# A change to a kernel

A Trainium2 kernel in Tile for eight cores. Each change is traced through the code before it is run; then its result is given, and at the end why.

## The inputs

From the reference program:

~~~python
D_MODEL = 1024
BATCH = 1
SEQ = 256
DEPTH = 2
GRID_W = 64
CTX_LEN = 256
N_MIXERS = 2
EPS = 1e-6
HY_SHORT_K = 3
HY_EMB_BANDS = 16
HY_EMB_DIM = 1 + 2 * HY_EMB_BANDS
HY_FILTER_HIDDEN = 64
HY_INNER_MLPS = 2
HY_DECAY_TARGET = 1e-2
HY_FAST_DECAY_PCT = 0.3
HY_SLOW_DECAY_PCT = 1.5
MLA_HEADS = D_MODEL // 128
MLA_NOPE = 128
MLA_ROPE = 64
MLA_QK = MLA_NOPE + MLA_ROPE
MLA_V = 128
MLA_Q_LORA = 384
MLA_KV_LORA = 256
ROPE_BASE = 10000.0
Q_BLOCK = 128
SOFTMAX_SCALE = MLA_QK ** -0.5
N_EXPERTS = 16
N_GROUPS = 4
EXPERTS_PER_GROUP = N_EXPERTS // N_GROUPS
TOPK_GROUPS = 1
TOP_K = 2
D_EXPERT = 512
D_SHARED = 512
kernel_name = "hybrid_hyena_mla_grouped_moe_dit"
F32 = jnp.float32
~~~

The reference program's inputs, by name, type and shape, before any split over the cores:

~~~text
x: bfloat16 [1, 256, 1024]
c: bfloat16 [1, 1024]
ctx: bfloat16 [1, 256, 1024]
c_ctx: bfloat16 [1024]
ada_w: bfloat16 [2, 1024, 6144]
ada_b: bfloat16 [2, 6144]
norm_mix_g: bfloat16 [2, 1024]
norm_ffn_g: bfloat16 [2, 1024]
hy_in_w: bfloat16 [1, 1024, 3072]
hy_in_b: bfloat16 [1, 3072]
hy_conv_w: bfloat16 [1, 3, 3072]
hy_conv_b: bfloat16 [1, 3072]
hy_f_w1: bfloat16 [1, 33, 64]
hy_f_b1: bfloat16 [1, 64]
hy_f_w2: bfloat16 [1, 2, 64, 64]
hy_f_b2: bfloat16 [1, 2, 64]
hy_f_w3: bfloat16 [1, 64, 2048]
hy_sin_freq: bfloat16 [1, 64]
hy_f_bias: bfloat16 [1, 1024]
hy_out_w: bfloat16 [1, 1024, 1024]
hy_out_b: bfloat16 [1, 1024]
mla_wq_down: bfloat16 [1, 1024, 384]
mla_q_norm_g: bfloat16 [1, 384]
mla_wq_up: bfloat16 [1, 384, 1536]
mla_wkv_down: bfloat16 [1, 1024, 320]
mla_kv_norm_g: bfloat16 [1, 256]
mla_wkv_up: bfloat16 [1, 256, 2048]
mla_q_head_g: bfloat16 [1, 192]
mla_k_head_g: bfloat16 [1, 192]
mla_wo: bfloat16 [1, 1024, 1024]
router_w: bfloat16 [1024, 16]
router_bias: bfloat16 [16]
exp_w1: bfloat16 [2, 16, 1024, 512]
exp_w3: bfloat16 [2, 16, 1024, 512]
exp_w2: bfloat16 [2, 16, 512, 1024]
sh_w1: bfloat16 [2, 1024, 512]
sh_w3: bfloat16 [2, 1024, 512]
sh_w2: bfloat16 [2, 512, 1024]
~~~

## The kernel

This version passes the check below. Parts that the changes do not touch are left out, as marked.

~~~python
import math
import ml_dtypes
import numpy as np
import concourse.bass as bass
import concourse.tile as tile
from concourse import mybir
from concourse.kernels.custom_comms.mesh import (
    tile_mesh_allgather_device,
    tile_mesh_alltoall_device,
)
AF = mybir.ActivationFunctionType
ALU = mybir.AluOpType
AX = mybir.AxisListType
F32 = mybir.dt.float32
BF16 = mybir.dt.bfloat16
F16 = mybir.dt.float16
I32 = mybir.dt.int32
PSUM = bass.MemoryType.PSUM
ALL8 = ("core_a", "core_b", "hbm")
GROUPS = [list(range(8))]
EPS = 1e-6
OVERFLOW = True
D = 1024
L = 256
def input_shard_spec():
    return {
        "c": (None, ALL8),
        "c_ctx": (ALL8,),
        "ada_w": (None, ALL8, None),
        "exp_w1": (None, ALL8, None, None),
        "exp_w3": (None, ALL8, None, None),
        "exp_w2": (None, ALL8, None, None),
        "mla_wq_up": (None, None, ALL8),
        "mla_wkv_up": (None, None, ALL8),
    }
def _bf(a):
    return np.ascontiguousarray(a.astype(ml_dtypes.bfloat16))
def _constants():
# ... lines 39 to 75 left out
    pr = np.zeros((4, 4, 3))
    order = {(i, j): r for r, (i, j) in enumerate([(0, 1), (0, 2), (0, 3), (1, 2), (1, 3), (2, 3)])}
    for g in range(4):
        for i in range(4):
            for jj, j in enumerate([q for q in range(4) if q != i]):
                pr[g, i, jj] = 24 - (6 * g + order[min(i, j), max(i, j)])
    out["prio"] = np.ascontiguousarray(np.broadcast_to(pr.reshape(1, 48), (64, 48)).astype(np.float32))
    return out
def kernel(tc, ins, outs, dump=None):
    nc = tc.nc
    if dump is None:
        dump = lambda name, ap: None
    K = {k: nc.inline_tensor(v, name="cst_" + k) for k, v in _constants().items()}
    pid = nc.partition_id()
    ctxs = []
    def pool(name, bufs, space=None):
        cm = (
            tc.tile_pool(name=name, bufs=bufs, space=space)
            if space is not None
            else tc.tile_pool(name=name, bufs=bufs)
        )
        p = cm.__enter__()
        ctxs.append(cm)
        return p
    wp = pool("weights", 1)
    wk = pool("work", 2)
    pmm = pool("pmm", 4, PSUM)
    pbp = pool("pbp", 1, PSUM)
    ptr = pool("ptr", 2, PSUM)
    psm = pool("psm", 1, PSUM)
    ecm = tc.tile_pool(name="early", bufs=1)
    ep = ecm.__enter__()
    cur = [ep]
    PERSIST = {"adab", "vb", "ones", "modB", "gs_f0", "gs_m1", "gs_f1", "rwx", "rbx", "x1", "onesf", "epsb"}
    EARLY = {"ada0a", "vecA", "zt", "fw1", "fw2", "fw3", "decay", "dftf", "dfti", "inw", "ada0b", "ada1", "outw", "rw",
             "rbias", "xt_x0", "xt_x1", "xt_ctx0", "xt_ctx1"}
    def sb(shape, dt, name, tag=None):
        return (wp if name in PERSIST else cur[0]).tile(shape, dt, name=name, tag=tag or name)
    def mm(shape=(128, 512)):
        return pmm.tile(list(shape), F32, name="mm", tag="mm")
    def load(shape, dt, name, src, eng=None, p=None, tag=None):
        t = (p or (ep if name in EARLY else wp)).tile(shape, dt, name=name, tag=tag or name)
        (eng or nc.sync).dma_start(t[:], src)
        return t
    def gate(inst, after, why="exchange first"):
        tc.add_manual_dep(inst.ins, after.ins.name, mybir.DependencyInfo(mybir.DependencyClass.Sync, mybir.DependencyReason.DATA),
                          reason=why)
    def order(inst, after):
        tc.add_manual_dep(inst.ins, after.ins.name,
                          mybir.DependencyInfo(mybir.DependencyClass.NoSync, mybir.DependencyReason.SCHED_ONLY), reason="queue order")
    chain = []
    def paced(dst, src, depth=4):
        d = nc.sync.dma_start(dst, src)
        if len(chain) >= depth:
            gate(d, chain[-depth], "pace")
        chain.append(d)
        return d
    def rws(ap):
        return ap.flatten().rearrange("(r c) -> r c", c=128)
    my = bass.ds(pid * 128, 128)
    ccol = sb([128, 2], BF16, "ccol")
    nc.sync.dma_start(ccol[:, 0:1], ins["c"][0, :].unsqueeze(1))
    nc.sync.dma_start(ccol[:, 1:2], ins["c_ctx"][:].unsqueeze(1))
    def ada_chunk(n):
        t = ep.tile([128, 2048], BF16, name="ada", tag="ada", bufs=4)
        nc.sync.dma_start(t[:], ins["ada_w"][n // 3, :, (n % 3) * 2048 : (n % 3 + 1) * 2048])
        return t
    ada = [ada_chunk(0)]
    vec1 = ep.tile([128, 2, 128], BF16, name="vec1")
    nc.gpsimd.memset(vec1[:, 1, :], 0.0)
    rows = {}
    def vrow(t, base, name, n, src, cols=128, c0=0, eng=None):
        if c0 == 0:
            rows[name] = (base, vrow.next)
            vrow.next += n
        r = rows[name][1]
        (eng or nc.gpsimd).dma_start(t[r : r + n, c0 : c0 + cols], src)
    vrow.next = 0
    ident = load([128, 128], BF16, "ident", K["ident"][:, :], eng=nc.scalar)
    xt = ep.tile([128, 4, D], BF16, name="xt")
    for i in range(4):
        nc.sync.dma_start(xt[:, i, :], ins[("x", "ctx")[i // 2]][0, (i % 2) * 128 : (i % 2 + 1) * 128, :])
    zt = load([33, L], F32, "zt", K["zt"][:, :], eng=nc.scalar)
    fw1 = load([33, 64], BF16, "fw1", ins["hy_f_w1"][0], eng=nc.scalar)
    vrow.next = 0
    v1 = vec1[:, 1, :]
    vrow(v1, 128, "freq", 1, ins["hy_sin_freq"][0:1, :], cols=64)
    vrow(v1, 128, "b1", 1, ins["hy_f_b1"][0:1, :], cols=64)
    vrow(v1, 128, "b2", 2, ins["hy_f_b2"][0, :, :], cols=64)
    vrow.next = 0
    vrow(vec1[:, 0, :], 0, "adab", 96, rws(ins["ada_b"][:, :]))
    vrow(vec1[:, 0, :], 0, "nmix", 16, rws(ins["norm_mix_g"][:, :]))
    vrow.next = 4
    vrow(v1, 128, "inb", 3, ins["hy_in_b"][0, :].rearrange("(j c) -> j c", j=3)[:, my], eng=nc.sync)
    vrow(v1, 128, "cw", 9, ins["hy_conv_w"][0].flatten().rearrange("(q c) -> q c", q=9)[:, my], eng=nc.sync)
    vrow(v1, 128, "cb", 3, ins["hy_conv_b"][0, :].rearrange("(j c) -> j c", j=3)[:, my], eng=nc.sync)
    fw2 = load([64, 2, 64], BF16, "fw2", ins["hy_f_w2"][0].rearrange("m a b -> a m b"), eng=nc.gpsimd)
    inw = ep.tile([128, 8, 3, 128], BF16, name="inw", tag="inw")
    def load_inw(j):
        return nc.sync.dma_start(
            inw[:, :, j, :],
            ins["hy_in_w"][0, :, j * D : (j + 1) * D].rearrange("(k p) c -> p k c", p=128)[:, :, my],
        )
    ones = sb([128, 128], F16, "ones")
    nc.vector.memset(ones[:], 1.0)
    onesf = sb([128, 128], F32, "onesf")
    nc.vector.memset(onesf[:], 1.0)
    def rsqrt(dst, src, shape, scale, nm):
        c = 0.703952253
        x = wk.tile(shape, F32, name="rs_x" + nm, tag="rs_x")
        y = wk.tile(shape, F32, name="rs_y" + nm, tag="rs_y")
        t = wk.tile(shape, F32, name="rs_t" + nm, tag="rs_t")
        nc.vector.tensor_scalar(x[:], src, scale, EPS, ALU.mult, ALU.add)
        nc.vector.tensor_scalar(y[:].bitcast(I32), x[:].bitcast(I32), -0.5, float(0x5F1FFFF9), ALU.mult, ALU.add)
        nc.vector.scalar_tensor_tensor(t[:], y[:], -1.0, x[:], ALU.mult, ALU.mult)
        nc.vector.tensor_tensor(t[:], t[:], y[:], ALU.mult)
        nc.vector.scalar_tensor_tensor(y[:], t[:], 2.38924456, y[:], ALU.add, ALU.mult)
        nc.vector.scalar_tensor_tensor(t[:], y[:], -0.5 * c * c * c, x[:], ALU.mult, ALU.mult)
        nc.vector.tensor_tensor(t[:], t[:], y[:], ALU.mult)
        nc.vector.scalar_tensor_tensor(dst, t[:], 1.5 * c, y[:], ALU.add, ALU.mult)
    TABLE_EXP, TABLE_SILU = "natural_log_exp_and_others", "silu_and_others"
    def table(name, after, before=None):
        t = nc.scalar.preload_act_table_set(name)
        order(t, after)
        return t
    def rsqrt_act(dst, src, scale, tab):
        order(nc.scalar.activation(dst, src, AF.Ln, scale=scale, bias=epsb[:]), tab)
        return nc.scalar.activation(dst, dst, AF.Exp, scale=-0.5)
    epsb = sb([128, 1], F32, "epsb")
    nc.gpsimd.memset(epsb[:], EPS)
    def allgather(out, in_, pat, sizes=None):
        tile_mesh_allgather_device(tc, out, in_, pat, sizes, replica_groups=GROUPS)
    def alltoall(out, in_):
        tile_mesh_alltoall_device(tc, out, in_, replica_groups=GROUPS)
    warm = sb([128, 1], F32, "warm")
    nc.vector.memset(warm[:], 0.0)
    nc.scalar.activation(warm[:], warm[:], AF.Silu)
    silc = sb([128, 2], F16, "silc")
    nc.scalar.activation(silc[:], ccol[:], AF.Silu)
    pA = psm.tile([128, 16, 2], F32, name="pA", tag="small")
    for j in range(16):
        pAi = nc.tensor.matmul(pA[:, j, :], ada[0][:, j * 128 : (j + 1) * 128], silc[:], start=True, stop=True)
    mA = sb([128, 32], F32, "mA")
    mAi = nc.vector.tensor_copy(mA[:], pA[:].rearrange("p a b -> p (a b)"))
    gA = sb([128, 8, 32], F32, "gA")
    allgather(gA[:], mA[:], "R p c -> S p R c")
    gate(load_inw(1), mAi)
    fw3 = load([64, 2, 128], BF16, "fw3", ins["hy_f_w3"][0].rearrange("a (m c) -> a m c", m=2)[:, :, my])
    decay = load([128, 2, 128], F32, "decay", K["decay"][:, bass.ds(pid, 1), :].rearrange("p o (t c) -> p (o t) c", t=2))
    load_inw(2)
    dftf = load([128, 2, 2, L], F16, "dftf", K["dftf"][:, :].rearrange("p (k s f) -> p k s f", k=2, s=2))
    load_inw(0)
    fbb = load([128, 128], BF16, "fbb", ins["hy_f_bias"][0:1, my].to_broadcast([128, 128]))
    identh = load([128, 128], F16, "identh", K["identh"][:, :])
    ada += [ada_chunk(1), ada_chunk(2)]
    dfti = load([128, 2, 2, L], F16, "dfti", K["dfti"][:, :].rearrange("p (k s f) -> p k s f", k=2, s=2))
    vb = sb([128, 384], F32, "vb")
    def columns(src, base, n):
        pt = ptr.tile([128, D], BF16, name="tr", tag="tr")
        order(nc.tensor.transpose(pt[:, 0:n], src[0:n, :], ident[0:n, 0:n]), pAi)
        nc.vector.tensor_copy(vb[:, base : base + n], pt[:, 0:n])
    columns(vec1[:, 1, :], 128, 32)
    columns(vec1[:, 0, :], 0, 112)
    adab = vb[:, 0:96]
    def col(name, i=0, n=1):
        r = rows[name][0] + rows[name][1] + i
        return vb[:, r : r + n]
    ss = sb([128, 4], F32, "ss")
    junk = [sb([128, D], BF16, "junk0", tag="ur"), sb([128, D], BF16, "junk1", tag="z1")]
    xT = sb([128, 8, 512], BF16, "xT")
    for i in range(4):
        if i % 2 == 0 or i == 3:
            nc.scalar.activation(junk[0][:], xt[:, i, :], AF.Square, accum_out=ss[:, i : i + 1])
        else:
            nc.vector.scalar_tensor_tensor(junk[1][:], xt[:, i, :], 1.0, xt[:, i, :], ALU.mult, ALU.mult,
                                           accum_out=ss[:, i : i + 1])
    for i in range(4):
        pt = ptr.tile([128, D], BF16, name="tr", tag="tr")
        for k in range(8):
            order(nc.tensor.transpose(pt[:, k * 128 : (k + 1) * 128], xt[:, i, k * 128 : (k + 1) * 128], ident[:]), pAi)
        (nc.vector.tensor_copy if i % 2 == 0 else nc.scalar.copy)(
            xT[:, :, i * 128 : (i + 1) * 128], pt[:].rearrange("p (k t) -> p k t", k=8))
    rs = sb([128, 4], F32, "rs4")
    rsqrt(rs[:], ss[:], [128, 4], 1.0 / D, "4")
    diag = sb([128, 4, 128], F32, "diag", tag="z2")
    for i in range(4):
        nc.vector.tensor_scalar(diag[:, i, :], ident[:], rs[:, i : i + 1], None, ALU.mult)
    prb = mm()
    for i in range(4):
        nc.tensor.matmul(prb[:, i * 128 : (i + 1) * 128], onesf[:], diag[:, i, :], start=True, stop=True)
    rbc = sb([128, 512], F32, "rbc")
    nc.scalar.copy(rbc[:], prb[:])
    fw1f = sb([33, 64], F32, "fw1f")
    nc.scalar.copy(fw1f[:], fw1[:])
    fw2f = sb([64, 2, 64], F32, "fw2f")
    nc.scalar.copy(fw2f[:], fw2[:])
    frq = sb([64, 4], F32, "frq")
    nc.vector.tensor_scalar(frq[:, 0:1], col("freq")[0:64], 1.0 / (2 * math.pi), None, ALU.mult)
    for m, nm in enumerate((("b1", 0), ("b2", 0), ("b2", 1))):
        nc.vector.tensor_tensor(frq[:, m + 1 : m + 2], col(*nm)[0:64], frq[:, 0:1], ALU.mult)
    MAGIC = 12582912.0
    hcur = zt
    for m in range(3):
        ph = mm()
        lhs = fw1f[:] if m == 0 else fw2f[:, m - 1, :]
        nc.tensor.matmul(ph[0:64, 0:L], lhs, hcur[:], start=True, stop=True)
        u = wk.tile([64, L], F32, name="fu")
        r = wk.tile([64, L], F32, name="fr")
        nc.vector.tensor_scalar(u[:], ph[0:64, 0:L], frq[:, 0:1], frq[:, m + 1 : m + 2], ALU.mult, ALU.add)
        nc.vector.tensor_scalar(r[:], u[:], MAGIC, MAGIC, ALU.add, ALU.subtract)
        nc.vector.tensor_tensor(u[:], u[:], r[:], ALU.subtract)
        hcur = wk.tile([64, L], F32 if m < 2 else F16, name=f"fh{m}")
        sini = nc.scalar.activation(hcur[:], u[:], AF.Sin, scale=6.283185)
    tabf0 = table(TABLE_EXP, sini)
    modA = sb([128, 16, 2], F32, "modA")
    nc.vector.tensor_reduce(modA[:].rearrange("p a b -> p (a b)"), gA[:].rearrange("p r c -> p c r"), AX.X, ALU.add)
    nc.vector.tensor_tensor(modA[:], modA[:], adab[:, 0:16].unsqueeze(2).to_broadcast([128, 16, 2]), ALU.add)
    gsA = sb([128, 8, 2], F32, "gsA")
    nc.vector.scalar_tensor_tensor(gsA[:], modA[:, 8:16, :], 1.0,
                                   col("nmix", 0, 8).unsqueeze(2).to_broadcast([128, 8, 2]), ALU.add, ALU.mult)
    shA = sb([128, 8, 2], F16, "shA")
    nc.gpsimd.tensor_copy(shA[:], modA[:, 0:8, :])
    dump("modA", modA)
    hT = sb([128, 8, 512], F16, "hT", tag="xt")
    for k in range(8):
        for b in range(2):
            sl = slice(b * 256, (b + 1) * 256)
            if (2 * k + b) % 3 == 2:
                nc.scalar.activation(hT[:, k, sl], xT[:, k, sl], AF.Copy, scale=gsA[:, k, b : b + 1])
            else:
                nc.vector.tensor_scalar(hT[:, k, sl], xT[:, k, sl], gsA[:, k, b : b + 1], None, ALU.mult)
    dump("hT", hT)
    pB = pbp.tile([128, 80, 2], F32, name="pB", tag="pB")
    def pBm(j0, j1):
        for j in range(j0, j1):
            src = ada[j // 16 + 1][:, (j % 16) * 128 : (j % 16 + 1) * 128]
            nc.tensor.matmul(pB[:, j, :], src, silc[:], start=True, stop=True)
    def filter_spectrum():
        pf = mm()
        for t in range(2):
            nc.tensor.matmul(pf[:, t * 256 : (t + 1) * 256], hcur[:, t * 128 : (t + 1) * 128],
                             fw3[:].rearrange("p m c -> p (m c)"), start=True, stop=True)
        hd_ = sb([128, 2, 2, 128], F32, "hdec")
        nc.vector.tensor_tensor(hd_[:], pf[:].rearrange("p (t m c) -> p t m c", t=2, m=2),
                                decay[:].unsqueeze(2).to_broadcast([128, 2, 2, 128]), ALU.mult)
        nc.vector.memset(hd_[0:1, 0, 1, :], 0.0)
        habs = sb([128, 4, 128], F16, "habs")
        nc.scalar.activation(habs[:].rearrange("p a c -> p (a c)"), hd_[:].rearrange("p a b c -> p (a b c)"), AF.Abs)
        pn = psm.tile([128, 128], F32, name="pn", tag="small")
        for q in range(4):
            nc.tensor.matmul(pn[:], ones[:], habs[:, q, :], start=q == 0, stop=q == 3)
        rn = sb([128, 128], F32, "rn")
        nc.vector.reciprocal(rn[:], pn[:])
        hsd = sb([128, 2, 2, 128], F16, "hsd")
        nc.gpsimd.tensor_tensor(hsd[:, :, 0, :], hd_[:, :, 0, :], hd_[:, :, 1, :], ALU.add)
        nc.gpsimd.tensor_tensor(hsd[:, :, 1, :], hd_[:, :, 0, :], hd_[:, :, 1, :], ALU.subtract)
        pk = mm()
        for s in range(2):
            for f in range(2):
                o = pk[:, (s * 2 + f) * 128 : (s * 2 + f + 1) * 128]
                for t in range(2):
                    nc.tensor.matmul(o, dftf[:, t, s, f * 128 : (f + 1) * 128], hsd[:, t, s, :], start=t == 0, stop=t == 1)
        kf = sb([128, 2, 2, 128], F16, "kf")
        nc.vector.tensor_tensor(kf[:].rearrange("p a b c -> p (a b) c"), pk[:].rearrange("p (q c) -> p q c", q=4),
                                rn[:].unsqueeze(1).to_broadcast([128, 4, 128]), ALU.mult)
        nc.gpsimd.tensor_tensor(kf[:, 0], kf[:, 0], fbb[:].unsqueeze(1).to_broadcast([128, 2, 128]), ALU.add)
        return kf
    z = []
    for j in (1, 2, 0):
        pu = mm()
        for k in range(8):
            nc.tensor.matmul(pu[:], inw[:, k, j, :], hT[:, k, :], start=k == 0, stop=k == 7)
        pcs = psm.tile([128, 2], F32, name="pcs", tag="small")
        for k in range(8):
            nc.tensor.matmul(pcs[:], inw[:, k, j, :], shA[:, k, :], start=k == 0, stop=k == 7)
        cst = sb([128, 2], F32, f"cst{j}")
        nc.vector.tensor_scalar(cst[:], pcs[:], col("inb", j), None, ALU.add)
        ur = ep.tile([128, 512], F32, name="ur", tag="ur")
        nc.vector.tensor_tensor(ur[:], pu[:], rbc[:], ALU.mult)
        up = ep.tile([128, 2, 258], F32, name="up", tag="up", bufs=2)
        nc.gpsimd.memset(up[:, :, 0:1], 0.0)
        nc.gpsimd.memset(up[:, :, 257:258], 0.0)
        for b in range(2):
            nc.scalar.activation(up[:, b, 1:257], ur[:, b * 256 : (b + 1) * 256], AF.Identity, bias=cst[:, b : b + 1])
        zz = sb([128, 2, 256], F32, f"z{j}")
        nc.scalar.activation(zz[:], up[:, :, 1:257], AF.Identity, scale=col("cw", 3 + j), bias=col("cb", j))
        nc.vector.scalar_tensor_tensor(zz[:], up[:, :, 0:256], col("cw", j), zz[:], ALU.mult, ALU.add)
        nc.vector.scalar_tensor_tensor(zz[:], up[:, :, 2:258], col("cw", 6 + j), zz[:], ALU.mult, ALU.add)
        z.append(zz)
        if j == 2:
            kf = filter_spectrum()
    z1, zv, z0 = z
    vg = sb([128, 2, 256], F16, "vg")
    nc.vector.tensor_tensor(vg[:], z1[:], zv[:], ALU.mult)
    dump("vg", vg)
    pBm(0, 32)
    pt = ptr.tile([128, D], F16, name="tr", tag="tr")
    for t in range(2):
        for b in range(2):
            q = t * 2 + b
            nc.tensor.transpose(pt[:, q * 128 : (q + 1) * 128], vg[:, b, t * 128 : (t + 1) * 128], identh[:])
    vgT = sb([128, 2, 2, 128], F16, "vgT")
    nc.scalar.copy(vgT[:].rearrange("p a b c -> p (a b c)"), pt[:, 0:512])
    V = []
    for s in range(2):
        pv = mm()
        for f in range(2):
            for t in range(2):
                nc.tensor.matmul(pv[:, f * 256 : (f + 1) * 256], dftf[:, t, s, f * 128 : (f + 1) * 128],
                                 vgT[:, t].rearrange("p b c -> p (b c)"), start=t == 0, stop=t == 1)
        vs = sb([128, 2, 2, 128], F16, f"vs{s}")
        nc.scalar.mul(vs[:].rearrange("p f b c -> p (f b c)"), pv[:], 1.0 / 16)
        V.append(vs[:])
    kre = kf[:, 0].unsqueeze(2).to_broadcast([128, 2, 2, 128])
    kim = kf[:, 1].unsqueeze(2).to_broadcast([128, 2, 2, 128])
    PQ = []
    for a0, a1, op, nm in ((kre, kim, ALU.subtract, "P"), (kim, kre, ALU.add, "Q")):
        ta = ep.tile([128, 2, 2, 128], F16, name="ta", tag="ta", bufs=2)
        tb = ep.tile([128, 2, 2, 128], F16, name="tb", tag="tb", bufs=2)
        nc.vector.tensor_tensor(ta[:], V[0], a0, ALU.mult)
        nc.vector.tensor_tensor(tb[:], V[1], a1, ALU.mult)
        q = sb([128, 2, 2, 128], F16, "spec" + nm)
        nc.vector.tensor_tensor(q[:], ta[:], tb[:], op)
        PQ.append(q)
    py = mm()
    for b in range(2):
        n = 0
        for s in range(2):
# ... lines 404 to 408 left out
    for b in range(2):
        ylast = nc.vector.tensor_tensor(ysend[:, :, b * 32 : (b + 1) * 32],
                                        py[:, b * 256 : (b + 1) * 256].rearrange("p (s t) -> p s t", s=8),
                                        z0[:, b].rearrange("p (s t) -> p s t", s=8), ALU.mult)
    dump("ysend", ysend)
    yall = sb([128, 8, 64], F16, "yall")
    alltoall(yall[:], ysend[:])
    xown = sb([64, D], BF16, "xown")
    nc.sync.dma_start(xown[0:32, :], ins["x"][0, bass.ds(pid * 32, 32), :])
    nc.sync.dma_start(xown[32:64, :], ins["ctx"][0, bass.ds(pid * 32, 32), :])
    ada += [ada_chunk(3), ada_chunk(4)]
    outw = ep.tile([128, 8, D], BF16, name="outw")
    for q in range(4):
        nc.sync.dma_start(outw[:, :, q * 256 : (q + 1) * 256],
                          ins["hy_out_w"][0][:, q * 256 : (q + 1) * 256].rearrange("(k p) c -> p k c", p=128))
    ada += [ada_chunk(5)]
    rw = load([128, 8, 16], BF16, "rw", ins["router_w"][:, :].rearrange("(k p) e -> p k e", p=128))
    rbias = load([64, 16], BF16, "rbias", ins["router_bias"][:].unsqueeze(0).to_broadcast([64, 16]))
    vec2 = ep.tile([128, 128], BF16, name="vec2")
    nc.gpsimd.memset(vec2[:], 0.0)
    vrow.next = 0
    vrow(vec2, 256, "nffn", 16, rws(ins["norm_ffn_g"][:, :]), eng=nc.sync)
    vrow(vec2, 256, "outb", 8, rws(ins["hy_out_b"][:, :]), eng=nc.sync)
    vrow(vec2, 256, "qng", 3, rws(ins["mla_q_norm_g"][:, :]), eng=nc.sync)
    vrow(vec2, 256, "kng", 2, rws(ins["mla_kv_norm_g"][:, :]), eng=nc.sync)
    vrow(vec2, 256, "qhn", 1, ins["mla_q_head_g"][0:1, 0:128], eng=nc.sync)
    vrow(vec2, 256, "khn", 1, ins["mla_k_head_g"][0:1, 0:128], eng=nc.sync)
    swap = (1, 0, 3, 2)
    for nm, key in (("qhr", "mla_q_head_g"), ("khr", "mla_k_head_g")):
        vrow(vec2, 256, nm, 1, ins[key][0:1, 128:192], cols=64, eng=nc.sync)
        for c0 in range(2):
            src = ins[key][0, 128:192].rearrange("(a h c) -> a h c", a=2, h=2)[:, 1 - c0, :].unsqueeze(0)
            r = rows[nm][1]
            dst = vec2[r : r + 1, 64:128].rearrange("p (a h c) -> p a h c", a=2, h=2)[:, :, c0, :]
            nc.sync.dma_start(dst, src)
    suf = load([128, 128], F16, "suf", K["suf"][:, :])
    iota = load([128, 512], F16, "iota", K["iota"][:, :])
    prio = load([64, 48], F32, "prio", K["prio"][:, :])
    W = {}
    def load_parts(t, src, rows_, parts, after=None):
        for h in range(parts):
            sl = slice(h * rows_ // parts, (h + 1) * rows_ // parts)
            d = paced(t[:, sl, :], src[:, sl, :], 8 // (4 // parts) if parts < 4 else 4)
            if after is not None and h == 0:
                gate(d, after)
    def load_exp(i, e, parts, after=None):
        for nm in ("w1", "w3", "w2"):
            rows_ = 4 if nm == "w2" else 8
            t = wp.tile([128, rows_, D if nm == "w2" else 512], BF16, name=f"{nm}_{i}_{e}", tag=f"{nm}_{e}")
            W[i, nm, e] = t
            load_parts(t, ins["exp_" + nm][i, e].rearrange("(k p) f -> p k f", p=128), rows_, parts, after)
            after = None
    def load_shared(i, parts):
        for nm in ("w1", "w3", "w2"):
            rows_ = 4 if nm == "w2" else 8
            t = wp.tile([128, rows_, D if nm == "w2" else 512], BF16, name=f"sh{nm}_{i}", tag=f"sh{nm}")
            W[i, "s" + nm[1]] = t
            load_parts(t, ins["sh_" + nm][i].rearrange("(k p) f -> p k f", p=128), rows_, parts)
    load_exp(0, 0, 2, ylast)
    columns(vec2, 256, 64)
    pBm(32, 80)
    mB = sb([128, 160], F32, "mB")
    nc.vector.tensor_copy(mB[:], pB[:].rearrange("p a b -> p (a b)"))
    gB = sb([128, 8, 160], F32, "gB", tag="inw")
    allgather(gB[:], mB[:], "R p c -> S p R c")
    modB = sb([128, 80, 2], F32, "modB")
    nc.vector.tensor_reduce(modB[:].rearrange("p a b -> p (a b)"), gB[:].rearrange("p r c -> p c r"), AX.X, ALU.add)
    nc.vector.tensor_tensor(modB[:], modB[:], adab[:, 16:96].unsqueeze(2).to_broadcast([128, 80, 2]), ALU.add)
    def modv(layer, which):
        j = layer * 48 + which * 8 - 16
        return modB[:, j : j + 8, :]
    def gains(layer, which, gname, nm):
        t = sb([128, 8, 2], F32, nm)
        nc.vector.scalar_tensor_tensor(t[:], modv(layer, which), 1.0,
                                       col(gname, layer * 8, 8).unsqueeze(2).to_broadcast([128, 8, 2]), ALU.add, ALU.mult)
        return t
    gs_f0 = gains(0, 4, "nffn", "gs_f0")
    gs_m1 = gains(1, 1, "nmix", "gs_m1")
    gs_f1 = gains(1, 4, "nffn", "gs_f1")
    def bc(v, nb, nt):
        return v[:, :, 0:nb].unsqueeze(3).to_broadcast([128, 8, nb, nt])
    pt = ptr.tile([128, D], BF16, name="tr", tag="tr")
    for k in range(8):
        nc.tensor.transpose(pt[:, k * 64 : (k + 1) * 64], xown[:, k * 128 : (k + 1) * 128], ident[0:64, 0:64])
    x0r = sb([128, 8, 2, 32], F32, "x0r")
    gob = sb([128, 8, 2], F32, "gob")
    nc.vector.tensor_tensor(gob[:], modv(0, 2), col("outb", 0, 8).unsqueeze(2).to_broadcast([128, 8, 2]), ALU.mult)
    nc.vector.tensor_tensor(x0r[:], pt[:, 0:512].rearrange("p (k b t) -> p k b t", k=8, b=2), bc(gob, 2, 32), ALU.add)
    rwx = sb([128, 8, 112], BF16, "rwx")
    rbx = sb([64, 96], F32, "rbx")
    rbr = sb([64, 16], F32, "rbr")
    nc.gpsimd.tensor_scalar(rbr[:], rbias[:], 0.5, None, ALU.add)
    nc.gpsimd.tensor_copy(rwx[:, :, 0:48].rearrange("p k (e j) -> p k e j", j=3), rw[:].unsqueeze(3).to_broadcast([128, 8, 16, 3]))
    nc.gpsimd.tensor_copy(rbx[:, 0:48].rearrange("p (e j) -> p e j", j=3), rbr[:].unsqueeze(2).to_broadcast([64, 16, 3]))
    rw4 = rw[:].rearrange("p k (g j) -> p k g j", g=4)
    rb4 = rbr[:].rearrange("p (g j) -> p g j", g=4)
    rwo = rwx[:, :, 48:96].rearrange("p k (g i j) -> p k g i j", g=4, i=4)
    rbo = rbx[:, 48:96].rearrange("p (g i j) -> p g i j", g=4, i=4)
    for ii in range(4):
        for lo, hi in ((0, ii), (ii + 1, 4)):
            if hi > lo:
                d0 = lo if lo < ii else lo - 1
                nc.gpsimd.tensor_copy(rwo[:, :, :, ii, d0 : d0 + hi - lo], rw4[:, :, :, lo:hi])
                nc.gpsimd.tensor_copy(rbo[:, :, ii, d0 : d0 + hi - lo], rb4[:, :, lo:hi])
    nc.gpsimd.tensor_copy(rwx[:, :, 96:112], rw[:])
    def norm_mod(x, nb, nt, gs, sh, nm, tab):
# ... lines 515 to 517 left out
        pss = psm.tile([128, n], F32, name="pss", tag="small")
# ... lines 519 to 529 left out
    def router(hb, n, nm, tab):
        pl = psm.tile([64, 112], F32, name="pl", tag="small")
# ... lines 532 to 554 left out
    C = 128
    def moe(i, x, hb, nb, nt, nm, loads=None):
        n = nb * nt
        Q = n // 16
        T = 8 * n
        ptk = ptr.tile([64, D], F16, name="tr", tag="tr")
# ... lines 561 to 575 left out
        pc = psm.tile([128, Q, 2], F32, name="pc", tag="small")
# ... lines 577 to 588 left out
        def chunk(j):
            io = iota[:, j * C : (j + 1) * C]
            P = sb([128, Q, 2, C], F16, f"P{j}" + nm, tag="P")
# ... lines 592 to 610 left out
            for e in range(2):
# ... lines 612 to 617 left out
                sl = wk.tile([128, 4 * C], F32, name="sl" + nm, tag="sl")
# ... lines 619 to 622 left out
                pgt = ptr.tile([128, T], F16, name="tr", tag="tr")
# ... lines 624 to 636 left out
            for o in range(8):
# ... lines 638 to 640 left out
                for b in range(nb):
# ... lines 642 to 649 left out
                    else:
                        tmp = wk.tile([128, 8, qb, 16], F16, name="ovf", tag="ovf")
# ... lines 652 to 672 left out
        sa = wk.tile([128, 4 * n], F32, name="sa" + nm, tag="sa")
# ... lines 674 to 702 left out
    lcm = tc.tile_pool(name="late", bufs=1, reuse_waits="tile")
# ... lines 704 to 709 left out
    wqd = lp.tile([128, 8, 384], BF16, name="wqd")
    wkvd = lp.tile([128, 8, 320], BF16, name="wkvd")
    wqu = lp.tile([128, 3, 192], BF16, name="wqu")
    wkvu = lp.tile([128, 2, 256], BF16, name="wkvu")
    hb = norm_mod(x1, 2, 32, gs_f0, modv(0, 3), "f0", tabf0)
    def loads0(gbi):
        load_exp(0, 1, 4, gbi)
        paced(wqd[:], ins["mla_wq_down"][0].rearrange("(k p) c -> p k c", p=128))
        paced(wkvd[:], ins["mla_wkv_down"][0].rearrange("(k p) c -> p k c", p=128))
        paced(wqu[:], ins["mla_wq_up"][0].rearrange("(k p) c -> p k c", p=128))
        paced(wkvu[:], ins["mla_wkv_up"][0].rearrange("(k p) c -> p k c", p=128))
        load_shared(0, 4)
    x2 = moe(0, x1, hb, 2, 32, "m0", loads0)
    wo = lp.tile([128, 8, D], BF16, name="wo", tag="wo")
# ... lines 724 to 731 left out
    def prep(op, *args):
        order(op(*args), moe.last["pool" if op == nc.gpsimd.tensor_copy else "dve"])
# ... lines 734 to 741 left out
    SCALE = 192.0 ** -0.5
# ... lines 743 to 762 left out
    pss = psm.tile([128, 96], F32, name="pss2", tag="small")
# ... lines 764 to 779 left out
    pj = psm.tile([128, 64], F32, name="pj", tag="small")
# ... lines 781 to 817 left out
    tq = wk.tile([128, 256], F32, name="tq")
# ... lines 819 to 835 left out
    for qt in range(2):
# ... lines 837 to 846 left out
        pt = ptr.tile([128, 512], F16, name="tr", tag="tr")
# ... lines 848 to 871 left out
        pt = mm()
# ... lines 873 to 882 left out
~~~

## The check

Each version is built for the chip and then run in the instruction-level simulator with its race detector on. The run must end, and the outputs must be finite and agree with the reference within bounds. A version can fail by a data race, a semaphore race, a deadlock, NaN or inf, wrong values, a read of memory that it has not written, or a refusal by the build. The simulator fills memory that was never written with NaN and refuses most reads of bytes that still belong to an earlier tile. Tile gives a tile its slot at its first write; tiles of one tag take their slots in the order in which the code first writes them, while other ready work may be reordered; a deadlock over slots is found when the kernel is built.

## Change 1, to the kernel above

~~~diff
--- before.py
+++ after.py
@@ -159,9 +159,9 @@
     fw1 = load([33, 64], BF16, "fw1", ins["hy_f_w1"][0], eng=nc.scalar)
     vrow.next = 0
     v1 = vec1[:, 1, :]
-    vrow(v1, 128, "freq", 1, ins["hy_sin_freq"][0:1, :], cols=64)
-    vrow(v1, 128, "b1", 1, ins["hy_f_b1"][0:1, :], cols=64)
-    vrow(v1, 128, "b2", 2, ins["hy_f_b2"][0, :, :], cols=64)
+    vrow(v1, 128, "freq", 1, ins["hy_sin_freq"][0:1, :], cols=64, eng=nc.scalar)
+    vrow(v1, 128, "b1", 1, ins["hy_f_b1"][0:1, :], cols=64, eng=nc.scalar)
+    vrow(v1, 128, "b2", 2, ins["hy_f_b2"][0, :, :], cols=64, eng=nc.scalar)
     vrow.next = 0
     vrow(vec1[:, 0, :], 0, "adab", 96, rws(ins["ada_b"][:, :]))
     vrow(vec1[:, 0, :], 0, "nmix", 16, rws(ins["norm_mix_g"][:, :]))
@@ -229,153 +229,188 @@
     identh = load([128, 128], F16, "identh", K["identh"][:, :])
     ada += [ada_chunk(1), ada_chunk(2)]
     dfti = load([128, 2, 2, L], F16, "dfti", K["dfti"][:, :].rearrange("p (k s f) -> p k s f", k=2, s=2))
+    front = tc.manual_schedule(
+        engines={mybir.EngineType.PE, mybir.EngineType.DVE, mybir.EngineType.Activation})
+    front.__enter__()
     vb = sb([128, 384], F32, "vb")
     def columns(src, base, n):
         pt = ptr.tile([128, D], BF16, name="tr", tag="tr")
-        order(nc.tensor.transpose(pt[:, 0:n], src[0:n, :], ident[0:n, 0:n]), pAi)
+        t = nc.tensor.transpose(pt[:, 0:n], src[0:n, :], ident[0:n, 0:n])
         nc.vector.tensor_copy(vb[:, base : base + n], pt[:, 0:n])
-    columns(vec1[:, 1, :], 128, 32)
-    columns(vec1[:, 0, :], 0, 112)
+        return t
     adab = vb[:, 0:96]
     def col(name, i=0, n=1):
         r = rows[name][0] + rows[name][1] + i
         return vb[:, r : r + n]
     ss = sb([128, 4], F32, "ss")
-    junk = [sb([128, D], BF16, "junk0", tag="ur"), sb([128, D], BF16, "junk1", tag="z1")]
     xT = sb([128, 8, 512], BF16, "xT")
-    for i in range(4):
-        if i % 2 == 0 or i == 3:
-            nc.scalar.activation(junk[0][:], xt[:, i, :], AF.Square, accum_out=ss[:, i : i + 1])
+    def square(i, eng):
+        if eng == "act":
+            junk = sb([128, D], BF16, f"junk{i}", tag="z0")
+            nc.scalar.activation(junk[:], xt[:, i, :], AF.Square, accum_out=ss[:, i : i + 1])
         else:
-            nc.vector.scalar_tensor_tensor(junk[1][:], xt[:, i, :], 1.0, xt[:, i, :], ALU.mult, ALU.mult,
+            junk = sb([128, D], BF16, f"junk{i}", tag="z1")
+            nc.vector.scalar_tensor_tensor(junk[:], xt[:, i, :], 1.0, xt[:, i, :], ALU.mult, ALU.mult,
                                            accum_out=ss[:, i : i + 1])
-    for i in range(4):
+    def transpose_x(i, copy):
         pt = ptr.tile([128, D], BF16, name="tr", tag="tr")
         for k in range(8):
-            order(nc.tensor.transpose(pt[:, k * 128 : (k + 1) * 128], xt[:, i, k * 128 : (k + 1) * 128], ident[:]), pAi)
-        (nc.vector.tensor_copy if i % 2 == 0 else nc.scalar.copy)(
-            xT[:, :, i * 128 : (i + 1) * 128], pt[:].rearrange("p (k t) -> p k t", k=8))
-    rs = sb([128, 4], F32, "rs4")
-    rsqrt(rs[:], ss[:], [128, 4], 1.0 / D, "4")
-    diag = sb([128, 4, 128], F32, "diag", tag="z2")
-    for i in range(4):
-        nc.vector.tensor_scalar(diag[:, i, :], ident[:], rs[:, i : i + 1], None, ALU.mult)
-    prb = mm()
-    for i in range(4):
-        nc.tensor.matmul(prb[:, i * 128 : (i + 1) * 128], onesf[:], diag[:, i, :], start=True, stop=True)
-    rbc = sb([128, 512], F32, "rbc")
-    nc.scalar.copy(rbc[:], prb[:])
+            t = nc.tensor.transpose(pt[:, k * 128 : (k + 1) * 128], xt[:, i, k * 128 : (k + 1) * 128], ident[:])
+            if i + k == 0:
+                order(t, pAi)
+        copy(xT[:, :, i * 128 : (i + 1) * 128], pt[:].rearrange("p (k t) -> p k t", k=8))
     fw1f = sb([33, 64], F32, "fw1f")
+    fw2f = sb([64, 2, 64], F32, "fw2f")
+    frq = sb([64, 4], F32, "frq")
+    MAGIC = 12582912.0
+    fh = [zt]
+    def filter_mm(m):
+        ph = mm()
+        lhs = fw1f[:] if m == 0 else fw2f[:, m - 1, :]
+        nc.tensor.matmul(ph[0:64, 0:L], lhs, fh[m][:], start=True, stop=True)
+        return ph
+    def filter_sin(m, ph):
+        u = wk.tile([64, L], F32, name="fu")
+        r = wk.tile([64, L], F32, name="fr")
+        nc.scalar.activation(u[:], ph[0:64, 0:L], AF.Identity, scale=frq[:, 0:1], bias=frq[:, m + 1 : m + 2])
+        nc.vector.tensor_scalar(r[:], u[:], MAGIC, MAGIC, ALU.add, ALU.subtract)
+        nc.gpsimd.tensor_tensor(u[:], u[:], r[:], ALU.subtract)
+        t = wk.tile([64, L], F32 if m < 2 else F16, name=f"fh{m}")
+        fh.append(t)
+        return nc.scalar.activation(t[:], u[:], AF.Sin, scale=6.283185)
+    hT = sb([128, 8, 512], F16, "hT", tag="hT")
+    modA = sb([128, 16, 2], F32, "modA")
+    gsA = sb([128, 8, 2], F32, "gsA")
+    shA = sb([128, 8, 2], F16, "shA")
+    def scale_x(k, eng):
+        for b in range(2):
+            sl = slice(b * 256, (b + 1) * 256)
+            if eng == "act":
+                nc.scalar.activation(hT[:, k, sl], xT[:, k, sl], AF.Copy, scale=gsA[:, k, b : b + 1])
+            else:
+                nc.vector.tensor_scalar(hT[:, k, sl], xT[:, k, sl], gsA[:, k, b : b + 1], None, ALU.mult)
     nc.scalar.copy(fw1f[:], fw1[:])
-    fw2f = sb([64, 2, 64], F32, "fw2f")
-    nc.scalar.copy(fw2f[:], fw2[:])
-    frq = sb([64, 4], F32, "frq")
+    transpose_x(0, nc.vector.tensor_copy)
+    columns(vec1[:, 1, :], 128, 32)
     nc.vector.tensor_scalar(frq[:, 0:1], col("freq")[0:64], 1.0 / (2 * math.pi), None, ALU.mult)
     for m, nm in enumerate((("b1", 0), ("b2", 0), ("b2", 1))):
         nc.vector.tensor_tensor(frq[:, m + 1 : m + 2], col(*nm)[0:64], frq[:, 0:1], ALU.mult)
-    MAGIC = 12582912.0
-    hcur = zt
-    for m in range(3):
-        ph = mm()
-        lhs = fw1f[:] if m == 0 else fw2f[:, m - 1, :]
-        nc.tensor.matmul(ph[0:64, 0:L], lhs, hcur[:], start=True, stop=True)
-        u = wk.tile([64, L], F32, name="fu")
-        r = wk.tile([64, L], F32, name="fr")
-        nc.vector.tensor_scalar(u[:], ph[0:64, 0:L], frq[:, 0:1], frq[:, m + 1 : m + 2], ALU.mult, ALU.add)
-        nc.vector.tensor_scalar(r[:], u[:], MAGIC, MAGIC, ALU.add, ALU.subtract)
-        nc.vector.tensor_tensor(u[:], u[:], r[:], ALU.subtract)
-        hcur = wk.tile([64, L], F32 if m < 2 else F16, name=f"fh{m}")
-        sini = nc.scalar.activation(hcur[:], u[:], AF.Sin, scale=6.283185)
-    tabf0 = table(TABLE_EXP, sini)
-    modA = sb([128, 16, 2], F32, "modA")
+    ph = filter_mm(0)
+    square(0, "act")
+    square(1, "dve")
+    transpose_x(1, nc.scalar.copy)
+    transpose_x(2, nc.vector.tensor_copy)
+    columns(vec1[:, 0, :], 0, 112)
+    square(2, "act")
+    transpose_x(3, nc.scalar.copy)
     nc.vector.tensor_reduce(modA[:].rearrange("p a b -> p (a b)"), gA[:].rearrange("p r c -> p c r"), AX.X, ALU.add)
     nc.vector.tensor_tensor(modA[:], modA[:], adab[:, 0:16].unsqueeze(2).to_broadcast([128, 16, 2]), ALU.add)
-    gsA = sb([128, 8, 2], F32, "gsA")
     nc.vector.scalar_tensor_tensor(gsA[:], modA[:, 8:16, :], 1.0,
                                    col("nmix", 0, 8).unsqueeze(2).to_broadcast([128, 8, 2]), ALU.add, ALU.mult)
-    shA = sb([128, 8, 2], F16, "shA")
     nc.gpsimd.tensor_copy(shA[:], modA[:, 0:8, :])
-    dump("modA", modA)
-    hT = sb([128, 8, 512], F16, "hT", tag="xt")
-    for k in range(8):
-        for b in range(2):
-            sl = slice(b * 256, (b + 1) * 256)
-            if (2 * k + b) % 3 == 2:
-                nc.scalar.activation(hT[:, k, sl], xT[:, k, sl], AF.Copy, scale=gsA[:, k, b : b + 1])
-            else:
-                nc.vector.tensor_scalar(hT[:, k, sl], xT[:, k, sl], gsA[:, k, b : b + 1], None, ALU.mult)
-    dump("hT", hT)
-    pB = pbp.tile([128, 80, 2], F32, name="pB", tag="pB")
-    def pBm(j0, j1):
-        for j in range(j0, j1):
-            src = ada[j // 16 + 1][:, (j % 16) * 128 : (j % 16 + 1) * 128]
-            nc.tensor.matmul(pB[:, j, :], src, silc[:], start=True, stop=True)
-    def filter_spectrum():
-        pf = mm()
-        for t in range(2):
-            nc.tensor.matmul(pf[:, t * 256 : (t + 1) * 256], hcur[:, t * 128 : (t + 1) * 128],
-                             fw3[:].rearrange("p m c -> p (m c)"), start=True, stop=True)
-        hd_ = sb([128, 2, 2, 128], F32, "hdec")
-        nc.vector.tensor_tensor(hd_[:], pf[:].rearrange("p (t m c) -> p t m c", t=2, m=2),
-                                decay[:].unsqueeze(2).to_broadcast([128, 2, 2, 128]), ALU.mult)
-        nc.vector.memset(hd_[0:1, 0, 1, :], 0.0)
-        habs = sb([128, 4, 128], F16, "habs")
-        nc.scalar.activation(habs[:].rearrange("p a c -> p (a c)"), hd_[:].rearrange("p a b c -> p (a b c)"), AF.Abs)
-        pn = psm.tile([128, 128], F32, name="pn", tag="small")
-        for q in range(4):
-            nc.tensor.matmul(pn[:], ones[:], habs[:, q, :], start=q == 0, stop=q == 3)
-        rn = sb([128, 128], F32, "rn")
-        nc.vector.reciprocal(rn[:], pn[:])
-        hsd = sb([128, 2, 2, 128], F16, "hsd")
-        nc.gpsimd.tensor_tensor(hsd[:, :, 0, :], hd_[:, :, 0, :], hd_[:, :, 1, :], ALU.add)
-        nc.gpsimd.tensor_tensor(hsd[:, :, 1, :], hd_[:, :, 0, :], hd_[:, :, 1, :], ALU.subtract)
-        pk = mm()
-        for s in range(2):
-            for f in range(2):
-                o = pk[:, (s * 2 + f) * 128 : (s * 2 + f + 1) * 128]
-                for t in range(2):
-                    nc.tensor.matmul(o, dftf[:, t, s, f * 128 : (f + 1) * 128], hsd[:, t, s, :], start=t == 0, stop=t == 1)
-        kf = sb([128, 2, 2, 128], F16, "kf")
-        nc.vector.tensor_tensor(kf[:].rearrange("p a b c -> p (a b) c"), pk[:].rearrange("p (q c) -> p q c", q=4),
-                                rn[:].unsqueeze(1).to_broadcast([128, 4, 128]), ALU.mult)
-        nc.gpsimd.tensor_tensor(kf[:, 0], kf[:, 0], fbb[:].unsqueeze(1).to_broadcast([128, 2, 128]), ALU.add)
-        return kf
-    z = []
-    for j in (1, 2, 0):
+    for k in range(5):
+        scale_x(k, "dve")
+    square(3, "act")
+    for k in range(5, 8):
+        scale_x(k, "act")
+    rs = sb([128, 4], F32, "rs4")
+    rsqrt(rs[:], ss[:], [128, 4], 1.0 / D, "4")
+    diag = sb([128, 4, 128], F16, "diag", tag="z2")
+    for i in range(4):
+        nc.vector.tensor_scalar(diag[:, i, :], ident[:], rs[:, i : i + 1], None, ALU.mult)
+    def in_proj(j):
         pu = mm()
         for k in range(8):
             nc.tensor.matmul(pu[:], inw[:, k, j, :], hT[:, k, :], start=k == 0, stop=k == 7)
         pcs = psm.tile([128, 2], F32, name="pcs", tag="small")
         for k in range(8):
             nc.tensor.matmul(pcs[:], inw[:, k, j, :], shA[:, k, :], start=k == 0, stop=k == 7)
+        return pu, pcs
+    cws = sb([128, 3], F32, "cws")
+    rbc = sb([128, 512], F32, "rbc")
+    def const_part(j, pcs):
         cst = sb([128, 2], F32, f"cst{j}")
         nc.vector.tensor_scalar(cst[:], pcs[:], col("inb", j), None, ALU.add)
-        ur = ep.tile([128, 512], F32, name="ur", tag="ur")
-        nc.vector.tensor_tensor(ur[:], pu[:], rbc[:], ALU.mult)
+        return cst
+    def short_conv(j, pu, cst):
+        zb = sb([128, 2], F32, f"zb{j}")
+        nc.vector.tensor_scalar(zb[:], cst[:], cws[:, j : j + 1], col("cb", j), ALU.mult, ALU.add)
         up = ep.tile([128, 2, 258], F32, name="up", tag="up", bufs=2)
-        nc.gpsimd.memset(up[:, :, 0:1], 0.0)
-        nc.gpsimd.memset(up[:, :, 257:258], 0.0)
+        nc.vector.tensor_tensor(up[:, :, 1:257], pu[:].rearrange("p (b t) -> p b t", b=2),
+                                rbc[:].rearrange("p (b t) -> p b t", b=2), ALU.mult)
+        nc.gpsimd.tensor_scalar(up[:, :, 0], cst[:], -1.0, None, ALU.mult)
+        nc.gpsimd.tensor_scalar(up[:, :, 257], cst[:], -1.0, None, ALU.mult)
+        zz = sb([128, 2, 256], F32, f"z{j}")
         for b in range(2):
-            nc.scalar.activation(up[:, b, 1:257], ur[:, b * 256 : (b + 1) * 256], AF.Identity, bias=cst[:, b : b + 1])
-        zz = sb([128, 2, 256], F32, f"z{j}")
-        nc.scalar.activation(zz[:], up[:, :, 1:257], AF.Identity, scale=col("cw", 3 + j), bias=col("cb", j))
+            nc.scalar.activation(zz[:, b], up[:, b, 1:257], AF.Identity, scale=col("cw", 3 + j), bias=zb[:, b : b + 1])
+        return up, zz
+    def taps(j, up, zz):
         nc.vector.scalar_tensor_tensor(zz[:], up[:, :, 0:256], col("cw", j), zz[:], ALU.mult, ALU.add)
         nc.vector.scalar_tensor_tensor(zz[:], up[:, :, 2:258], col("cw", 6 + j), zz[:], ALU.mult, ALU.add)
-        z.append(zz)
-        if j == 2:
-            kf = filter_spectrum()
-    z1, zv, z0 = z
+    pB = pbp.tile([128, 80, 2], F32, name="pB", tag="pB")
+    def pBm(j0, j1):
+        for j in range(j0, j1):
+            src = ada[j // 16 + 1][:, (j % 16) * 128 : (j % 16 + 1) * 128]
+            nc.tensor.matmul(pB[:, j, :], src, silc[:], start=True, stop=True)
+    u1 = in_proj(1)
+    filter_sin(0, ph)
+    prb = mm()
+    for i in range(4):
+        nc.tensor.matmul(prb[:, i * 128 : (i + 1) * 128], ones[:], diag[:, i, :], start=True, stop=True)
+    nc.scalar.copy(rbc[:], prb[:])
+    nc.scalar.copy(fw2f[:], fw2[:])
+    ph = filter_mm(1)
+    nc.vector.tensor_tensor(cws[:], col("cw", 0, 3), col("cw", 3, 3), ALU.add)
+    nc.vector.tensor_tensor(cws[:], cws[:], col("cw", 6, 3), ALU.add)
+    v1_ = short_conv(1, u1[0], const_part(1, u1[1]))
+    u2 = in_proj(2)
+    filter_sin(1, ph)
+    ph = filter_mm(2)
+    taps(1, *v1_)
+    v2_ = short_conv(2, u2[0], const_part(2, u2[1]))
+    sini = filter_sin(2, ph)
+    u0 = in_proj(0)
+    tabf0 = table(TABLE_EXP, sini)
+    taps(2, *v2_)
     vg = sb([128, 2, 256], F16, "vg")
-    nc.vector.tensor_tensor(vg[:], z1[:], zv[:], ALU.mult)
+    nc.vector.tensor_tensor(vg[:], v1_[1][:], v2_[1][:], ALU.mult)
     dump("vg", vg)
-    pBm(0, 32)
+    cst0 = const_part(0, u0[1])
+    pf = mm()
+    for t in range(2):
+        nc.tensor.matmul(pf[:, t * 256 : (t + 1) * 256], fh[3][:, t * 128 : (t + 1) * 128],
+                         fw3[:].rearrange("p m c -> p (m c)"), start=True, stop=True)
+    hd_ = sb([128, 2, 2, 128], F32, "hdec")
+    nc.vector.tensor_tensor(hd_[:], pf[:].rearrange("p (t m c) -> p t m c", t=2, m=2),
+                            decay[:].unsqueeze(2).to_broadcast([128, 2, 2, 128]), ALU.mult)
+    nc.vector.memset(hd_[0:1, 0, 1, :], 0.0)
     pt = ptr.tile([128, D], F16, name="tr", tag="tr")
     for t in range(2):
         for b in range(2):
             q = t * 2 + b
             nc.tensor.transpose(pt[:, q * 128 : (q + 1) * 128], vg[:, b, t * 128 : (t + 1) * 128], identh[:])
+    habs = sb([128, 4, 128], F16, "habs")
+    nc.scalar.activation(habs[:].rearrange("p a c -> p (a c)"), hd_[:].rearrange("p a b c -> p (a b c)"), AF.Abs)
+    hsd = sb([128, 2, 2, 128], F16, "hsd")
+    nc.vector.tensor_tensor(hsd[:, :, 0, :], hd_[:, :, 0, :], hd_[:, :, 1, :], ALU.add)
+    nc.gpsimd.tensor_tensor(hsd[:, :, 1, :], hd_[:, :, 0, :], hd_[:, :, 1, :], ALU.subtract)
     vgT = sb([128, 2, 2, 128], F16, "vgT")
     nc.scalar.copy(vgT[:].rearrange("p a b c -> p (a b c)"), pt[:, 0:512])
+    pn = psm.tile([128, 128], F32, name="pn", tag="small")
+    for q in range(4):
+        nc.tensor.matmul(pn[:], ones[:], habs[:, q, :], start=q == 0, stop=q == 3)
+    rn = sb([128, 128], F32, "rn")
+    nc.vector.reciprocal(rn[:], pn[:])
+    pk = mm()
+    for s in range(2):
+        for f in range(2):
+            o = pk[:, (s * 2 + f) * 128 : (s * 2 + f + 1) * 128]
+            for t in range(2):
+                nc.tensor.matmul(o, dftf[:, t, s, f * 128 : (f + 1) * 128], hsd[:, t, s, :], start=t == 0, stop=t == 1)
+    kf = sb([128, 2, 2, 128], F16, "kf")
+    nc.vector.tensor_tensor(kf[:].rearrange("p a b c -> p (a b) c"), pk[:].rearrange("p (q c) -> p q c", q=4),
+                            rn[:].unsqueeze(1).to_broadcast([128, 4, 128]), ALU.mult)
+    nc.vector.tensor_tensor(kf[:, 0], kf[:, 0], fbb[:].unsqueeze(1).to_broadcast([128, 2, 128]), ALU.add)
     V = []
     for s in range(2):
         pv = mm()
@@ -386,6 +421,8 @@
         vs = sb([128, 2, 2, 128], F16, f"vs{s}")
         nc.scalar.mul(vs[:].rearrange("p f b c -> p (f b c)"), pv[:], 1.0 / 16)
         V.append(vs[:])
+    v0_ = short_conv(0, u0[0], cst0)
+    pBm(0, 32)
     kre = kf[:, 0].unsqueeze(2).to_broadcast([128, 2, 2, 128])
     kim = kf[:, 1].unsqueeze(2).to_broadcast([128, 2, 2, 128])
     PQ = []
@@ -397,6 +434,8 @@
         q = sb([128, 2, 2, 128], F16, "spec" + nm)
         nc.vector.tensor_tensor(q[:], ta[:], tb[:], op)
         PQ.append(q)
+    taps(0, *v0_)
+    z0 = v0_[1]
     py = mm()
     for b in range(2):
         n = 0
@@ -410,6 +449,7 @@
         ylast = nc.vector.tensor_tensor(ysend[:, :, b * 32 : (b + 1) * 32],
                                         py[:, b * 256 : (b + 1) * 256].rearrange("p (s t) -> p s t", s=8),
                                         z0[:, b].rearrange("p (s t) -> p s t", s=8), ALU.mult)
+    front.__exit__(None, None, None)
     dump("ysend", ysend)
     yall = sb([128, 8, 64], F16, "yall")
     alltoall(yall[:], ysend[:])
~~~

### Trace

**Step 1. The diff, hunk by hunk.**
- Hunk 1: the four `freq`, `b1`, `b2` rows move from the gpsimd to the scalar DMA queue. Same bytes of `vec1[:, 1, :]`.
- Hunk 2: opens `tc.manual_schedule` for PE, DVE and Activation, then rewrites the front. `junk` moves to tags `z0`/`z1`, `hT` gets its own tag, `ur` goes, `diag` becomes F16 against `ones`, the short convolution folds its bias, and some elementwise work changes engine. Tags: `tr` (2), `mm` (4), `small` (1), `up` (2), `fu`/`fr` (2), `z0`..`z2` (1).
- Hunks 3 and 4: `short_conv(0)`, `pBm(0, 32)` and `taps(0)` take later places; `z0 = v0_[1]`.
- Hunk 5: closes the region.

**Step 2. Rows of vec1.** Does a row arrive before `nc.gpsimd.memset(vec1[:, 1, :], 0.0)`? Both touch the same bytes of `vec1[:, 1, :]`, so Tile orders the DMA after the memset; the scalar queue only waits. Rows are freq 0, b1 1, b2 2-3, inb 4-6, cw 7-15, cb 16-18, inside the 32 that `columns(vec1[:, 1, :], 128, 32)` transposes. The other half fills rows 0-111, and 112 are read.

**Step 3. Names and first reads.** `frq` reads `col("freq")` after the first `columns`. `modA` and `gsA` read columns within 0-111 after the second. `fh` starts as `[zt]`; `filter_sin(0)` appends before `filter_mm(1)` reads `fh[1]`, `filter_sin(1)` before `fh[2]`, and `filter_sin(2)` before `pf` reads `fh[3]`, which is F16 as before. `fw2f` is copied ahead of `filter_mm(1)`. `cws` and `rbc` are written before `short_conv(1)`. All four `ss` columns come from `square(0)` to `square(3)`, ahead of `rsqrt`. No read precedes its writer.

**Step 4. Can the fixed order deadlock over `mm`?** The twelve tiles in order are ph0, pu1, prb, ph1, pu2, ph2, pu0, pf, pk, pv0, pv1, py. With four slots taken cyclically:
- pu2 takes ph0's slot, last read by the Identity in `filter_sin(0, ph)`, which is earlier.
- ph2 takes pu1's slot, released by `short_conv(1, ...)`, earlier.
- pu0 takes prb's, released by the copy to `rbc`.
- pf takes ph1's, released by `filter_sin(1, ph)`.
- pk takes pu2's, released by `short_conv(2, ...)`.
- pv0 takes ph2's, released by `filter_sin(2, ph)`.
- pv1 would take pu0's, but `v0_ = short_conv(0, u0[0], cst0)` stands after the V loop.

That last entry needs following. If slots were strictly cyclic, PE would hold at pv1 until DVE runs `up = pu0 * rbc`. DVE has before it `kf`, the `fbb` add and `zb`; these need pk, rn and cst0, all produced by PE work ahead of pv1. No DVE instruction up to there reads `vs1`. So the hold ends. If any free slot serves, one is already free, since only pu0, pk and pv0 can still hold slots at pv1. py is then after everything.

**Step 5. The other slots.** `small`, one buffer: pA ends at the `mA` copy; pcs1 ends at `const_part(1)` before `in_proj(2)`; pcs2 ends at `const_part(2)` before `in_proj(0)`; pcs0 ends at `cst0 = const_part(0, u0[1])` before `pn`. `pn` ends at the reciprocal.

`tr`: x0, col1, x1, x2, col0, x3, vg. Each is copied out in the statement after its transposes, except vg's, whose copy follows Abs on ACT; Abs needs only `hd_`. `columns` waits on no later PE instruction.

`up`: the third tile takes the first's slot, released by `taps(1)`, well before. `z2`: diag ends at the `prb` matmuls, before zz2. `z0`: junk3 ends at `square(3)`. `z1`: junk1 ends before zz1. `fu`: the third takes the first's slot after the first Sin. No cycle remains here.

**Step 6. Cross-engine waits through gpsimd.** The gpsimd subtract in `filter_sin(0)` needs `r` from DVE, and Sin needs the subtract. Between them ACT has nothing that DVE needs for `r`. The edge fills of `up` need only `cst`, and `taps` consume them later. `shA` needs `modA`. Every edge points forward in program order.

**Step 7. Convolution arithmetic.** The old interior was cw0(u₋+c)+cw1(u+c)+cw2(u₊+c)+cb. The new one is taps on u plus `zb` = c·(cw0+cw1+cw2)+cb. Does `cws` pair the right rows? `col("cw", 0, 3)`, `col("cw", 3, 3)` and `col("cw", 6, 3)` sum rows j, 3+j, 6+j, exactly those read as taps. At index 0 the old left tap was zero; now cw0·(−c) from `up[:, :, 0]` cancels cw0·c in `zb`. Index 257 is symmetric. `cst` is [128, 2] per b, matching `up[:, :, 0]`. The result agrees up to rounding.

**Step 8. Precision and operands.** F16 `diag` rounds rs by at most about 5e-4 relative; each column has one nonzero times 1.0, so the sum adds no error. F16 meets F16 `ones`. Identity on `ph` reads PSUM from ScalarE, which the Trainium skill's PSUM page allows; it also bars GpSimd from PSUM, and the gpsimd operands `u`, `r`, `cst`, `up`, `hd_` and `hsd` are in SBUF. `up` multiplies one PSUM input by SBUF `rbc`, within one PSUM tensor per VectorE instruction. The two scalars of `zb` are both F32.

**Step 9. has_written.** `pk` and `pv` close each t-pair before the next `start` in that bank; `prb` and `pB` are single matmuls. A later `start` clears bits, not data, so finished columns stay.

**Step 10. Activation tables.** `tabf0` follows `sini`. Later ACT work in the region is Identity, Abs and Copy, and those are cheap functions; the skill's ScalarE page names relu, copy, identity and abs as filler in every set.

**Step 11. Space.** `hT` adds 8192 bytes, `ur` frees 2048, and `zb`/`cws` add about 128. Printed tiles, in bytes: the early pool is about 109,312 (ada and outw 16,384 each; xt, xT and hT 8,192 each; inw 6,144; z tags 6,144; up 4,160; the rest smaller). Weights are about 83,360, taking `x1` as 2,048, with the expert and shared tags at 73,728. Work is about 18,624. The sum is near 211,296 against roughly 212,992 (208 KiB) in the skill's SBUF page. Printed tiles fit by about 1.7 KB. Left-out tiles of the early pool could use that margin, so it stays an open risk rather than a finding.

**Step 12. Removed orders and the tail.** `order(..., pAi)` goes from most transposes; they are in PE's fixed order behind the first, which keeps it. `columns(vec2, 256, 64)` runs after the exit with its data dependences. `pBm(0, 32)` precedes `pBm(32, 80)` and `ada_chunk(5)`'s slot reuse is as ordered by the tile. `z0[:, b]` for `ysend` is read after `taps(0)`.

**Step 13. Weighing.** No printed line yields a race, cycle, unwritten read or wrong value. The riskiest new access is pv1's possible reuse of pu0's bank, closed because DVE reaches `short_conv(0, u0[0], cst0)` without needing pv1. The remaining doubt is the tight SBUF sum and the left-out lines; a refusal over space would be the likeliest failure. The forecast is a pass.

Verdict before the run: it passes the check (chance of passing: 75 in 100).

### Result

The version passed the check.

## Why change 1 passed

A near version deadlocked:

~~~text
concourse.bass_interp.DeadlockException: Deadlock detected!
Tile ada_578 (needed by I-579, InstDMACopy from kernel.py::141) is waiting for a slot of tag 'ada' (without tag= or offset=, a tile's tag is its name) of pool 'early' (bufs=4); all of that tag's slots are held by ada_202, ada_204, ada_569, ada_571.
Tile pn_456 (needed by I-457, InstMatmult from kernel.py::398) is waiting for a slot of tag 'small' of pool 'psm' (bufs=1); all of that tag's slots are held by pcs_424.
If the tiles on a line above must be live at the same time, raise bufs= for their tag or give some of them another tag.
[cut]
~~~

From that version to this one:

~~~diff
--- before.py
+++ after.py
@@ -329,7 +329,9 @@
     cws = sb([128, 3], F32, "cws")
     rbc = sb([128, 512], F32, "rbc")
-    def short_conv(j, pu, pcs):
+    def const_part(j, pcs):
         cst = sb([128, 2], F32, f"cst{j}")
         nc.vector.tensor_scalar(cst[:], pcs[:], col("inb", j), None, ALU.add)
+        return cst
+    def short_conv(j, pu, cst):
         zb = sb([128, 2], F32, f"zb{j}")
         nc.vector.tensor_scalar(zb[:], cst[:], cws[:, j : j + 1], col("cb", j), ALU.mult, ALU.add)
@@ -361,10 +363,10 @@
     nc.vector.tensor_tensor(cws[:], col("cw", 0, 3), col("cw", 3, 3), ALU.add)
     nc.vector.tensor_tensor(cws[:], cws[:], col("cw", 6, 3), ALU.add)
-    v1_ = short_conv(1, *u1)
+    v1_ = short_conv(1, u1[0], const_part(1, u1[1]))
     u2 = in_proj(2)
     filter_sin(1, ph)
     ph = filter_mm(2)
     taps(1, *v1_)
-    v2_ = short_conv(2, *u2)
+    v2_ = short_conv(2, u2[0], const_part(2, u2[1]))
     sini = filter_sin(2, ph)
     u0 = in_proj(0)
@@ -374,4 +376,5 @@
     nc.vector.tensor_tensor(vg[:], v1_[1][:], v2_[1][:], ALU.mult)
     dump("vg", vg)
+    cst0 = const_part(0, u0[1])
     pf = mm()
     for t in range(2):
@@ -419,5 +422,5 @@
         nc.scalar.mul(vs[:].rearrange("p f b c -> p (f b c)"), pv[:], 1.0 / 16)
         V.append(vs[:])
-    v0_ = short_conv(0, *u0)
+    v0_ = short_conv(0, u0[0], cst0)
     pBm(0, 32)
     kre = kf[:, 0].unsqueeze(2).to_broadcast([128, 2, 2, 128])
~~~

The easiest place to break was the one-buffer PSUM tag `small`. `in_proj(0)` writes its `pcs` there, and `pn` needs the same slot. `cst0 = const_part(0, u0[1])` keeps it right. It is the last reader of that `pcs`, and it stands on DVE ahead of the `hd_` multiply and of `nc.vector.reciprocal(rn[:], pn[:])`.

In the near version that read sat inside `short_conv(0, *u0)`, after the V loop. The message names `pn_456` waiting on tag `small` (bufs=1), held by `pcs_424`. `pcs_424` is the `pcs` of `in_proj(0)`: tiles of one tag take their slots in written order, and that tile is the one written just before `pn`. `front` fixes DVE's order, so the read stood behind the reciprocal and `kf`. The reciprocal needed `pn`, and `pn` needed the slot.

The `ada` line of the message is likely a consequence. The two chunks that `pBm(0, 32)` reads were never released, since PE stood at `pn`.

The rule is that a slot is freed only after its tile's last access and that a manually scheduled engine runs in written order. The slot half comes from the message; the order half comes from the code's `tc.manual_schedule`, with the builder's exact behaviour inferred. The deadlock was found when the kernel was built, so the near version gives no program for a chip. This pass settles nothing about the chip.

The trace in hindsight. The forecast was right. Step 5 decided it: "pcs0 ends at `cst0 = const_part(0, u0[1])` before `pn`" is exactly what the near version lacked. Step 13 instead put the risk on pv1's `mm` slot; the near message shows tag `small` was the place that broke.

Step 11's total rested on sizes not printed (`x1`, `ysend`, `ovf`). The pass settles that the build found space, and that no slot cycle remains in the build.

To carry over. When a change fixes an engine's order by hand, check for each one-buffer tag that the old tile's last reader stands, on its engine, before anything that depends on the next tile of that tag.
